# A change to a kernel

A Trainium2 kernel in raw Bass. Each change is traced through the code before it is run; then its result is given, and at the end why.

## The inputs

From the reference program:

~~~python
D_MODEL = 1024
BATCH = 1
SEQ = 2048
DEPTH = 1
CTX_LEN = 256
GRID_W = 64
D_MIX = D_MODEL
CHUNK = 128
EPS = 1e-6
RET_HEADS = 4
RET_WIDTH = D_MIX // 2
RET_DK = RET_WIDTH // RET_HEADS
RET_DV = RET_WIDTH // RET_HEADS
ROPE_BASE = 10000.0
SSD_WIDTH = D_MIX - RET_WIDTH
SSD_HEADDIM = 64
SSD_HEADS = SSD_WIDTH // SSD_HEADDIM
SSD_GROUPS = 2
SSD_HPG = SSD_HEADS // SSD_GROUPS
SSD_STATE = 128
SSD_CONV = 5
SSD_CONV_CH = SSD_WIDTH + 2 * SSD_GROUPS * SSD_STATE
D_PROJ = 4 * RET_WIDTH + SSD_WIDTH + SSD_CONV_CH + 2 * SSD_HEADS
MOE_GROUPS = 4
EXPERTS_PER_GROUP = 8
N_EXPERTS = MOE_GROUPS * EXPERTS_PER_GROUP
TOP_K = 2
D_EXPERT = D_MODEL // 2
MOE_BLOCK = 128
kernel_name = "hybrid_retention_ssd_hmoe_prefix_dit"
~~~

The reference program's inputs, by name, type and shape:

~~~text
x: float32 [1, 2048, 1024]
c: float32 [1, 1024]
ctx: float32 [1, 256, 1024]
c_ctx: float32 [1024]
w_mod: float32 [1, 1024, 6144]
b_mod: float32 [1, 6144]
norm_pre_mix: float32 [1, 1024]
norm_post_mix: float32 [1, 1024]
norm_pre_ffn: float32 [1, 1024]
norm_post_ffn: float32 [1, 1024]
w_in: float32 [1, 1024, 3600]
w_out: float32 [1, 1024, 1024]
ret_decay_f: float32 [1, 4]
ret_decay_b: float32 [1, 4]
ret_gn_w: float32 [1, 512]
ssd_conv_w: float32 [1, 5, 1024]
ssd_conv_b: float32 [1, 1024]
ssd_dt_bias_f: float32 [1, 8]
ssd_dt_bias_b: float32 [1, 8]
ssd_a_log_f: float32 [1, 8]
ssd_a_log_b: float32 [1, 8]
ssd_d: float32 [1, 8]
ssd_norm_w: float32 [1, 512]
moe_w_rg: float32 [1, 1024, 4]
moe_b_rg: float32 [1, 4]
moe_w_re: float32 [1, 4, 1024, 8]
moe_b_re: float32 [1, 4, 8]
moe_w_gate: float32 [1, 32, 1024, 512]
moe_w_up: float32 [1, 32, 1024, 512]
moe_w_down: float32 [1, 32, 512, 1024]
~~~

## The kernel

This version passes the check below. Parts that the changes do not touch are left out, as marked.

~~~python
from contextlib import ExitStack
import numpy as np
import concourse.bass as bass
from concourse import mybir
F32 = mybir.dt.float32
I32 = mybir.dt.int32
F32R = mybir.dt.float32r
U32 = mybir.dt.uint32
ALU = mybir.AluOpType
ACT = mybir.ActivationFunctionType
AX = mybir.AxisListType.X
P = 128
D = 1024
KD = D // P
SEQ = 2048
CTX = 256
NT = (SEQ + CTX) // P
NCT = CTX // P
NL = SEQ // P
RH = 4
RW = 512
SH = 8
SP_ = 64
# ... lines 24 to 37 left out
    def __init__(self, sem, per=1, credit=0):
        self.sem, self.per, self.credit = sem, per, credit
    def at(self, turn, n=None):
        return turn * self.per + (self.credit + (self.per if n is None else n))
class Landing:
    def __init__(self, sems, dmas=1, credit=0):
        self.sems, self.dmas, self.credit = sems, dmas, credit
    def sem(self, slot):
        return self.sems[slot]
    def at(self, use):
        return use * (16 * self.dmas) + (16 * self.dmas + self.credit)
class Kit:
# ... lines 50 to 56 left out
    def counter(self, name, per=1, credit=0):
        return Counter(self.semaphore(name), per, credit)
    def landing(self, name, slots=1, dmas=1, credit=0):
        return Landing([self.semaphore(f"{name}{s}") for s in range(slots)], dmas, credit)
# ... lines 61 to 64 left out
    def sb(self, name, shape, dt=F32, stack=None):
        return (stack or self.keep).enter_context(self.nc.sbuf_tensor(name, shape, dt))
# ... lines 67 to 72 left out
def globals_of(kit):
    return {
        "ident": kit.sb("ident", [P, P]),
        "csil": kit.sb("csil", [P, 2, KD]),
        "cols": kit.sb("cols", [P, 2, KD, 2]),
        "neghalf": kit.sb("neghalf", [P, 16]),
        "eps": kit.sb("eps", [P, 12]),
    }
def mixing_globals_of(kit, st):
# ... lines 82 to 88 stand in the diff
        "Dtot": kit.sb("Dtot", [P, 2, RH], stack=st),
        "sf": kit.sb("sf", [P, 2, 2, 512], stack=st),
    }
def routing_globals_of(kit):
    return {
        "tri": kit.sb("tri", [P, 5, P]),
        "mod": kit.sb("mod", [P, 4, D]),
        "wn": kit.sb("wn", [P, KD]),
        "slots": kit.sb("slots", [P, 2, NL], I32),
        "wtop": kit.sb("wtop", [P, 2, NL]),
# ... lines 99 to 101 left out
def tile_of(dram, t, lo=None, hi=None):
    v = dram[bass.ds(t, 1), :, :] if lo is None else dram[bass.ds(t, 1), :, lo:hi]
    return v.rearrange("o p f -> p (o f)")
def modulation(nc, kit, io, g, dram):
    NMOD = 4
    with ExitStack() as st:
# ... lines 108 to 115 left out
        both = kit.sb("both", [P, KD, P], stack=st)
# ... lines 117 to 132 left out
        def _(sp):
            for n, src in enumerate((io["c"].rearrange("a d -> (a d)"), io["c_ctx"])):
                sp.dma_start(ccol[:, n, :], src.rearrange("(k p) -> p k", p=P), allow_slow_non_contiguous=True).then_inc(c_in.sem(0), 16)
            sp.dma_start(ncol[:, :], io["norm_pre_mix"].rearrange("o (k p) -> p (o k)", p=P), allow_slow_non_contiguous=True).then_inc(n_in.sem(0), 16)
            sp.dma_start(g["ident"][:, :], io["ident"]).then_inc(n_in.sem(0), 16)
# ... lines 138 to 184 left out
                m = nc.tensor.transpose(colT[:, b // 4, b % 4], shift_scale[:, b * P:(b + 1) * P], g["ident"][:, :])
# ... lines 186 to 217 left out
def projection(nc, kit, io, g, dram):
    NGR = NT // 2
    HALF = KD * 512 // 2
    NB = 6
# ... lines 222 to 234 left out
    with ExitStack() as st:
# ... lines 236 to 243 left out
        tok = kit.sb("tok", [P, 2, 3 * 512], stack=st)
# ... lines 245 to 259 left out
        ssq = kit.counter("x_ssq", 2)
        rstd = kit.counter("x_rstd", 2)
# ... lines 262 to 333 left out
                        sp.dma_start(tile_of(dram["tok"], pair * 2 + j, first + lo, first + hi), tok[:, j, lo:hi]).then_inc(tok_out.sem(j), 16)
# ... lines 335 to 370 left out
        def _(act):
# ... lines 372 to 378 left out
            def modulate(t, s, j, ctx):
# ... lines 380 to 383 left out
                for k in range(KD):
                    m = nc.scalar.activation(hraw[:, k], xT[:, k], ACT.Identity,
                                             bias=g["cols"][:, 0, k, c:c + 1], scale=g["cols"][:, 1, k, c:c + 1])
# ... lines 387 to 424 left out
        def _(pe):
# ... lines 426 to 432 left out
                    m = nc.tensor.transpose(xT[:, k], xn[:, j, k * P:(k + 1) * P], g["ident"][:, :])
# ... lines 434 to 439 left out
            def products(t, p, turn, s, ctx, o):
                c, j = OUTS[p][o]
                bank = acc[:, o % NB]
# ... lines 443 to 476 left out
        def _(dve):
# ... lines 478 to 495 left out
            def turned(t, turn, j, n, o):
# ... lines 497 to 537 left out
def convolution(nc, kit, io, g, dram):
# ... lines 539 to 542 left out
    with ExitStack() as st:
# ... lines 544 to 549 left out
        bias = kit.sb("dt_bias", [P, 2, SH], stack=st)
# ... lines 551 to 558 left out
        lg = kit.sb("lg", [P, 2, RH], stack=st)
        dec = kit.sb("ret_decay", [P, 2, RH], stack=st)
# ... lines 561 to 563 left out
        nrow = kit.sb("nrow", [P, 3, D], stack=st)
        acc = kit.ps("dt_sums", [P, 2, 512], st)
        rows = kit.ps("mod_rows", [P, 2, 512], st)
        m_in = kit.landing("mod_small_in", dmas=4)
        wm_in = kit.landing("wmod_rest_in", 2)
        spread = kit.counter("c_lat_spread")
# ... lines 570 to 576 stand in the diff
        u_out = kit.landing("conv_out", 2, dmas=2, credit=32)
        padded = kit.counter("conv_padded", 6)
        tap = kit.counter("conv_tap", CONV, credit=CONV)
        silu = kit.counter("conv_silu", 1, credit=1)
        dstep = kit.counter("dt_step", 20)
# ... lines 582 to 586 left out
        def _(sp):
            for s in range(2):
                sp.sem_inc(u_out.sem(s), u_out.credit)
            one = small_in.sem(0)
            for k in range(CONV):
                sp.dma_start(cw[:, k], io["ssd_conv_w"][0, k, :].rearrange("(c p) -> p c", p=P), allow_slow_non_contiguous=True).then_inc(one, 16)
            sp.dma_start(cb[:], io["ssd_conv_b"].rearrange("o (c p) -> p (o c)", p=P), allow_slow_non_contiguous=True).then_inc(one, 16)
            for n, d in enumerate("fb"):
                sp.dma_start(bias[:, n], io[f"ssd_dt_bias_{d}"].to_broadcast([P, SH])).then_inc(one, 16)
                sp.dma_start(alog[:, n], io[f"ssd_a_log_{d}"].to_broadcast([P, SH])).then_inc(one, 16)
                sp.dma_start(dec[:, n], io[f"ret_decay_{d}"].to_broadcast([P, RH])).then_inc(one, 16)
# ... lines 598 to 604 stand in the diff
            sp.wait_ge(padded.sem, padded.at(0))
            def load(t, use, s):
                sp.wait_ge(tap.sem, tap.at(t - 2 + 1, 0))
                src = tile_of(dram["ch"], t)
                sp.dma_start(u[:, s, 2:2 + CTX], src[:, 0:CTX]).then_inc(u_in.sem(s), 16)
                sp.dma_start(u[:, s, LAT + 2:LAT + 2 + SEQ], src[:, CTX:CTX + SEQ]).then_inc(u_in.sem(s), 16)
            def store(t, use, s):
                sp.wait_ge(silu.sem, silu.at(t))
                dst = tile_of(dram["u"], t)
# ... lines 614 to 627 left out
        def _(pool):
# ... lines 629 to 631 left out
            pool.wait_ge(small_in.sem(0), small_in.at(0))
            pool.wait_ge(raw_in.sem(0), raw_in.at(0))
            for n, src in enumerate(("norm_post_mix", "norm_pre_ffn", "norm_post_ffn")):
                pool.dma_start(nrow[:, n, :], io[src].to_broadcast([P, D])).then_inc(m_in.sem(0), 16)
            pool.dma_start(bm[:], io["b_mod"][:, 4 * 512:].to_broadcast([P, NMOD * 512])).then_inc(m_in.sem(0), 16)
# ... lines 637 to 640 left out
            nc.gpsimd.tensor_scalar(nrow[:], nrow[:], float(D) ** 0.5, None, ALU.mult).then_inc(gained.sem, 1)
            pool.wait_ge(gained.sem, 1)
            done = 1
            for t in range(NMOD):
# ... lines 645 to 648 left out
                row, half = t // 2, slice(t % 2 * 512, (t % 2 + 1) * 512)
                part = g["mod"][:, row, half]
                nc.gpsimd.tensor_tensor(part, part, bm[:, t * 512:(t + 1) * 512], ALU.add).then_inc(gained.sem, 1)
# ... lines 652 to 666 left out
                    m = nc.tensor.matmul(acc[:, 0, t * 16:(t + 1) * 16], dtc[:, t * P:(t + 1) * P], g["ident"][0:32, n * 16:(n + 1) * 16], start=(n == 0), stop=(n == 1))
# ... lines 668 to 773 left out
def heads(v, n):
    return v.unsqueeze(2).to_broadcast([P, v.shape[1], n])
def tile_row(t4, t, k):
    return t4[:, bass.ds(t, 1), k, :].rearrange("p o h -> p (o h)")
def states(nc, kit, io, g, dram):
    TURNS = NT + NCT
    with ExitStack() as st:
        kv = kit.sb("s_kv", [P, 4, D], stack=st)
        uc = kit.sb("s_u", [P, 4, 6, P], stack=st)
        kd = kit.sb("s_kd", [P, 2, 512], stack=st)
        xw = kit.sb("s_xw", [P, 2, 512], stack=st)
        bt = kit.sb("s_bt", [P, 2, SG * P], stack=st)
        sb = kit.sb("s_sb", [P, 2, 2, 512], stack=st)
# ... lines 787 to 793 left out
        turned = kit.counter("s_transposed", 2, credit=8)
        bts = kit.counter("s_b_ready", 1, credit=2)
        kds = kit.counter("s_k_decayed", 1, credit=4)
        xws = kit.counter("s_x_weighted", 1, credit=2)
        dec_r = kit.counter("s_ret_decayed")
        dec = kit.counter("s_ssd_decayed")
        ups = kit.counter("s_update_ready", 1, credit=4)
        news = kit.counter("s_state_ready", 2, credit=4)
# ... lines 802 to 812 left out
        def _(sp):
            def load(t, ring, use, s, tile, back, state, stored):
                n = ring[1]
                sp.wait_ge(ups.sem, ups.at(t - 4))
                sp.wait_ge(kds.sem, kds.at(t - 4))
                sp.dma_start(kv[:, n], tile_of(dram["tok"], tile, 512, 3 * 512)).then_inc(kv_in.sem(n), 16)
                sp.wait_ge(turned.sem, turned.at(t - 4))
                sp.dma_start(uc[:, n], dram["u"][0:6, :, bass.ds(tile * P, P)].rearrange("c p t -> p c t")).then_inc(u_in.sem(n), 16)
# ... lines 821 to 831 left out
                                                heads(g["Dk"][:, int(back)], P), ALU.mult).then_inc(kds.sem, 1)
# ... lines 833 to 837 left out
        def _(pe):
            pe.sem_inc(turned.sem, turned.credit)
            pe.sem_inc(ups.sem, ups.credit)
            def body(t, ring, use, s, tile, back, state, stored):
# ... lines 842 to 844 left out
                    m = nc.tensor.transpose(xT[:, s, c * P:(c + 1) * P], uc[:, ring[1], c], g["ident"][:, :])
                m.then_inc(turned.sem, 1)
                pe.wait_ge(bts.sem, bts.at(t - 2))
                for c in range(SG):
                    m = nc.tensor.transpose(bT[:, s, c * P:(c + 1) * P], uc[:, ring[1], 4 + c], g["ident"][:, :])
                m.then_inc(turned.sem, 1)
                pe.wait_ge(kds.sem, kds.at(t))
                pe.wait_ge(news.sem, news.at(t - 2))
                for h in range(RH):
                    nc.tensor.matmul(up[:, s, 0, h * P:(h + 1) * P], kd[:, s, h * P:(h + 1) * P], kv[:, ring[1], 512 + h * P:512 + (h + 1) * P], start=True, stop=True)
                pe.wait_ge(xws.sem, xws.at(t))
# ... lines 856 to 858 left out
                m.then_inc(ups.sem, 1)
            turns(pe, body)
        @block.scalar
        def _(act):
            act.sem_inc(bts.sem, bts.credit)
            def body(t, ring, use, s, tile, back, state, stored):
                if stored:
                    act.wait_ge(news.sem, news.at(t - 1))
                    act.dma_start(tile_of(dram["sb"], tile), state[:, s].rearrange("p a b -> p (a b)")).then_inc(s_out.sem(s), 16)
                act.wait_ge(turned.sem, turned.at(t, 2))
                act.wait_ge(ups.sem, ups.at(t - 2))
                nc.scalar.activation(bt[:, s], bT[:, s, 0:SG * P], ACT.Copy).then_inc(bts.sem, 1)
            turns(act, body)
            for s in range(2):
                act.wait_ge(s_out.sem(s), 16 * NL // 2)
        @block.vector
        def _(dve):
            dve.sem_inc(xws.sem, xws.credit)
            dve.sem_inc(news.sem, news.credit)
            def body(t, ring, use, s, tile, back, state, stored):
                dve.wait_ge(turned.sem, turned.at(t, 1))
                dve.wait_ge(ups.sem, ups.at(t - 2))
                nc.vector.tensor_tensor(xw[:, s].rearrange("p (h e) -> p h e", h=SH), xT[:, s].rearrange("p (h e) -> p h e", h=SH),
                                                heads(tile_row(g["E"], tile, 4 if back else 1), SP_), ALU.mult).then_inc(xws.sem, 1)
                dve.wait_ge(zero.sem, zero.at(0))
                dve.wait_ge(news.sem, news.at(t - 1))
                nc.vector.tensor_tensor(sd[:, 0].rearrange("p (h e) -> p h e", h=RH), state[:, s, 0].rearrange("p (h e) -> p h e", h=RH),
                                                heads(g["Dtot"][:, int(back)], P), ALU.mult).then_inc(dec_r.sem, 1)
                dve.wait_ge(dec_r.sem, dec_r.at(t))
                dve.wait_ge(dec.sem, dec.at(t))
                dve.wait_ge(ups.sem, ups.at(t))
                if stored:
                    dve.wait_ge(s_out.sem(1 - s), s_out.at(use - 1 if s else use - 2))
                for n in (1, 0):
                    nc.vector.tensor_tensor(state[:, 1 - s, n], sd[:, n], up[:, s, n], ALU.add).then_inc(news.sem, 1)
# ... lines 894 to 900 stand in the diff
        qd = kit.sb("m_qd", [P, 2, 512], stack=st)
        xs = kit.sb("m_xs", [P, 512], stack=st)
        bt = kit.sb("m_bt", [P, SG * P], stack=st)
        kd = kit.sb("m_kd", [P, 512], stack=st)
        xw = kit.sb("m_xw", [P, 512], stack=st)
        dav = kit.sb("m_dav", [P, 2, SH * P], stack=st)
        sT = kit.sb("m_sT", [P, 512], stack=st)
# ... lines 908 to 914 stand in the diff
        yr = kit.sb("m_yr", [P, 512], stack=st)
# ... lines 916 to 924 stand in the diff
        y_out = kit.landing("m_y_out", 2, credit=16)
        turned = kit.counter("m_transposed", 4, credit=4)
        left = kit.counter("m_transposed_copied", 4, credit=4)
        qdec = kit.counter("m_q_decayed", 2, credit=2)
        davs = kit.counter("m_da_spread", 2, credit=2)
        kds = kit.counter("m_k_decayed", 1, credit=1)
        xws = kit.counter("m_x_weighted", 1, credit=1)
        prod = kit.counter("m_products", 3, credit=3)
        exps = kit.counter("m_decays_exp", 1, credit=1)
        sTs = kit.counter("m_scores_decayed", 1, credit=1)
        spreads = kit.counter("m_steps_spread", 1)
        gate = kit.counter("m_decays_gated", 2, credit=2)
        yret = kit.counter("m_y_ret", 1, credit=1)
        yssd = kit.counter("m_y_ssd", 2, credit=2)
        upr = kit.counter("m_ret_update_ready", 1, credit=1)
# ... lines 940 to 951 stand in the diff
        yssdn = kit.counter("m_ssd_normed", 1, credit=1)
        w_out_in = kit.landing("w_out_in", dmas=KD)
        block = st.enter_context(nc.Block())
        def turns(eng, body):
            body(-1, -1, 1)
            with eng.Fori(0, NL // 2 - 1) as i:
                for s in range(2):
                    body(i * 2 + s, i, s)
            for s in range(2):
                body(NL - 2 + s, NL // 2 - 1, s)
        def there(t):
            return not isinstance(t, int) or 0 <= t < NL
        def by(v, n):
            return v.rearrange("p (h e) -> p h e", h=n)
        @block.sync
        def _(sp):
# ... lines 968 to 994 stand in the diff
                nc.gpsimd.tensor_tensor(by(dav[:, d], SH), g["tri"][:, 2 * d].unsqueeze(1).to_broadcast([P, SH, P]),
                                        heads(tile_row(g["dd"], t + NCT, 2 + d), P), ALU.mult).then_inc(davs.sem, 1)
            def body(t, use, s):
                if there(t + 1):
                    spread(t + 1, 0)
                if there(t):
                    pool.wait_ge(stats.sem, stats.at(t))
# ... lines 1002 to 1026 stand in the diff
            for x in (turned, prod, yret, yssd, upr, ups):
                pe.sem_inc(x.sem, x.credit)
            ident = g["ident"][:, :]
# ... lines 1030 to 1036 stand in the diff
                    m = nc.tensor.transpose(bank[:, b, c * P:(c + 1) * P], src(c), ident)
                m.then_inc(turned.sem, 1)
            def body(t, use, s):
                n, nuse = 1 - s, use + s
                if there(t):
# ... lines 1042 to 1064 stand in the diff
                        for c in range(SG):
                            m = nc.tensor.matmul(bank[:, b, c * 256:(c + 1) * 256], uc[:, s, 6 + c], state[:, c * 256:(c + 1) * 256], start=True, stop=True)
                    m.then_inc(yssd.sem, 1)
                    pe.wait_ge(xws.sem, xws.at(t))
                    pe.wait_ge(left.sem, left.at(t, 4))
                    pe.wait_ge(gate.sem, gate.at(t))
                    for c in range(SG):
# ... lines 1072 to 1079 stand in the diff
                    turn(t + 1, n, 2, lambda c: uc[:, n, c], 4)
                    turn(t + 1, n, 3, lambda c: uc[:, n, 4 + c], SG)
                    pe.wait_ge(news.sem, news.at(t, 1))
                    for h in range(RH):
                        m = nc.tensor.matmul(bank[:, 4, h * P:(h + 1) * P], qk[:, 1, h * P:(h + 1) * P], qk[:, 0, h * P:(h + 1) * P], start=True, stop=True)
                    m.then_inc(prod.sem, 1)
                    pe.wait_ge(news.sem, news.at(t))
                    for c in range(SG):
                        m = nc.tensor.matmul(bank[:, 7, c * P:(c + 1) * P], uc[:, n, 4 + c], uc[:, n, 6 + c], start=True, stop=True)
                    m.then_inc(prod.sem, 1)
                    pe.wait_ge(davs.sem, davs.at(t + 1))
                    pe.wait_ge(ysum.sem, ysum.at(t, 2))
                    for half in range(2):
                        for d in range(2):
                            m = nc.tensor.matmul(bank[:, 5 + half], g["tri"][:, 1 + 2 * d], dav[:, d, half * 512:(half + 1) * 512], start=(d == 0), stop=(d == 1))
                    m.then_inc(prod.sem, 1)
# ... lines 1096 to 1102 stand in the diff
                for h in range(SH):
                    m = nc.scalar.activation(G[:, h], g["tri"][:, 0], ACT.Identity,
                                             scale=g["dd"][:, bass.ds(t + NCT, 1), 0, h:h + 1].rearrange("p a b -> p (a b)"),
                                             bias=g["dd"][:, bass.ds(t + NCT, 1), 1, h:h + 1].rearrange("p a b -> p (a b)"))
                m.then_inc(spreads.sem, 1)
# ... lines 1108 to 1121 stand in the diff
                    nc.scalar.activation(bt[:], bank[:, 3, 0:SG * P], ACT.Copy).then_inc(left.sem, 1)
                if there(t):
                    act.wait_ge(ssd_gated.sem, ssd_gated.at(t))
                    nc.scalar.activation(sq[:], t1[:], ACT.Square, accum_out=rs[:, 4:5]).then_inc(ssq.sem, 1)
                if there(t + 1):
# ... lines 1127 to 1132 stand in the diff
            turns(act, body)
            for s in range(2):
# ... lines 1135 to 1142 stand in the diff
                    dve.wait_ge(spreads.sem, spreads.at(t))
                    dve.wait_ge(exps.sem, exps.at(t))
                    nc.vector.tensor_tensor(L[:], L[:], G[:], ALU.mult).then_inc(gate.sem, 1)
                    dve.wait_ge(gate.sem, gate.at(t, 1))
                    dve.wait_ge(prod.sem, prod.at(t, 2))
                    nc.vector.tensor_tensor(L[:].rearrange("p (c r) n -> p c r n", c=SG), L[:].rearrange("p (c r) n -> p c r n", c=SG),
                                            bank[:, 7, 0:SG * P].rearrange("p (c n) -> p c n", c=SG).unsqueeze(2).to_broadcast([P, SG, SH // SG, P]), ALU.mult).then_inc(gate.sem, 1)
                    dve.wait_ge(yret.sem, yret.at(t))
                    for h in range(RH):
                        m = nc.vector.bn_stats(bn[:, h], bank[:, 0, h * P:(h + 1) * P])
                    m.then_inc(stats.sem, 1)
                    dve.wait_ge(stats.sem, stats.at(t, 1))
                    dve.wait_ge(upr.sem, upr.at(t))
                    dve.wait_ge(dec.sem, dec.at(t))
                    nc.vector.tensor_tensor(g["sf"][:, 1 - s, 0], sd[:, 0], bank[:, 4], ALU.add).then_inc(news.sem, 1)
# ... lines 1158 to 1198 stand in the diff
        w = g["w_out"]
        wh = kit.sb("r_w_high", [P, KD, D], F32R, stack=st)
        wl = kit.sb("r_w_low", [P, KD, D], F32R, stack=st)
        wr = kit.sb("r_wr", [P, KD, NG + NE], stack=st)
        br = kit.sb("r_br", [P, NG + NE], stack=st)
        y = kit.sb("r_y", [P, 2, D], stack=st)
        x = kit.sb("r_x", [P, 2, D], stack=st)
        yT = kit.sb("r_yT", [P, 2, 2, KD, P], F32R, stack=st)
        hT = kit.sb("r_hT", [P, 2, KD, P], stack=st)
        sq = kit.sb("r_sq", [P, D], stack=st)
# ... lines 1209 to 1213 left out
        py = kit.ps("r_py", [P, 2, 2, 512], st)
# ... lines 1215 to 1234 left out
        both = kit.sb("o_both", [P, 2, NE], stack=st)
# ... lines 1236 to 1254 left out
        NA, NB = 15, 8
# ... lines 1256 to 1264 left out
        wsc = kit.counter("r_w_scaled")
# ... lines 1266 to 1270 left out
        prod = kit.counter("r_product")
# ... lines 1272 to 1289 left out
        def there(t):
            return 0 <= t < NL
        @block.sync
        def _(sp):
# ... lines 1294 to 1305 left out
            one = w_l.sem(0)
# ... lines 1307 to 1353 left out
        def _(pe):
            for x_ in (hTt, lgp):
                pe.sem_inc(x_.sem, x_.credit)
            ident = g["ident"][:, :]
# ... lines 1358 to 1447 left out
        def _(dve):
# ... lines 1449 to 1455 left out
            def choose(r):
# ... lines 1457 to 1464 left out
                V.tensor_tensor(l8[:, s, 0:NG], pl[:, 0:NG], br[:, 0:NG], ALU.add).then_inc(lgs.sem, 1)
                V.tensor_tensor(le[:].rearrange("p a b -> p (a b)"), pl[:, NG:NG + NE], br[:, NG:NG + NE], ALU.add).then_inc(lgs.sem, 1)
# ... lines 1467 to 1483 left out
            def place(r):
# ... lines 1485 to 1495 left out
                link(V.tensor_tensor(rank[:], pr[:, 0:NE], first[:], ALU.add))
                link(V.tensor_tensor(wr2[:], oh[:, s], rank[:].unsqueeze(1).to_broadcast([P, 2, NE]), ALU.mult))
                link(V.tensor_reduce(sl[:], wr2[:], AX, ALU.add))
                link(V.tensor_copy(g["slots"][:, :, r], sl[:]))
                if r == NL - 1:
                    link(V.tensor_scalar(nb[:], pr[0:1, NE:2 * NE], 1.0, float(P - 1), ALU.max, ALU.add))
                    link(V.tensor_single_scalar(g["blocks"][:], nb[:], 7, ALU.arith_shift_right))
            def body(t, use, s):
                if there(t + 1):
                    dve.wait_ge(yTh.sem, yTh.at(t + 1))
                    nc.vector.tensor_tensor(yT[:, 1 - s, 1], pT[:], yT[:, 1 - s, 0].bitcast(F32), ALU.subtract).then_inc(yTl.sem, 1)
# ... lines 1507 to 1513 stand in the diff
                if there(t - 1):
                    dve.wait_ge(rstd_x.sem, rstd_x.at(t - 1))
                    dve.wait_ge(h2_out.sem(1 - s), h2_out.at(use + (s - 2)))
                    dve.wait_ge(hTt.sem, hTt.at(t - 3)) if there(t - 3) else None
                    nc.vector.scalar_tensor_tensor(out=h2[:, 1 - s], in0=x1[:, 1 - s], scalar=ss[:, 3:4], in1=g["mod"][:, 2], op0=ALU.mult, op1=ALU.mult).then_inc(h2m.sem, 1)
                    dve.wait_ge(h2m.sem, h2m.at(t - 1))
                    nc.vector.tensor_tensor(h2[:, 1 - s], h2[:, 1 - s], g["mod"][:, 1], ALU.add).then_inc(h2s.sem, 1)
                if there(t):
# ... lines 1522 to 1526 left out
                    dve.wait_ge(x_in.sem(s), x_in.at(use))
                    dve.wait_ge(x1_out.sem(s), x1_out.at(use - 1))
                    if there(t - 2):
                        dve.wait_ge(h2m.sem, h2m.at(t - 2))
                    nc.vector.tensor_tensor(x1[:, s], yn[:], x[:, s], ALU.add).then_inc(x1s.sem, 1)
# ... lines 1532 to 1545 left out
def experts(nc, kit, io, g, dram):
    MAXB = NL
    HALF = THIRD // 2
    with ExitStack() as st:
# ... lines 1550 to 1567 left out
        y_out = kit.landing("e_y_out")
# ... lines 1569 to 1587 left out
        def over_blocks(eng, body, enter=None):
# ... lines 1589 to 1591 left out
            left = eng.alloc_register("e_blocks_left")
            def one(following):
# ... lines 1594 to 1621 left out
        def _(pool):
# ... lines 1623 to 1643 left out
            def load(b, row, following):
                advance(b)
                pool.wait_ge(xTt.sem, xTt.at(b - 1))
                pool.sem_inc(junk.sem, 1)
                pool.dma_start(ids[:], dram["ids"][bass.ds(row, P), :]).then_inc(ids_in.sem(0), 16)
                pool.wait_ge(ids_in.sem(0), ids_in.at(b))
                pool.sem_inc(junk.sem, 1)
                gather()
                scatter(b)
# ... lines 1653 to 1664 left out
        def _(pe):
            for x_ in (xTt, prodG, hTt, prodY):
                pe.sem_inc(x_.sem, x_.credit)
            ident = g["ident"][:, :]
# ... lines 1669 to 1787 left out
def combine(nc, kit, io, g, dram):
    B = 3
    with ExitStack() as st:
# ... lines 1791 to 1799 left out
        ssq = kit.counter("c_ssq")
        eps_added = kit.counter("c_eps_added")
        rstd = kit.counter("c_rstd")
# ... lines 1803 to 1810 left out
        def _(sp):
            def load(t):
                if t >= B:
                    sp.wait_ge(summed.sem, summed.at(t - B))
                for k in range(2):
                    sp.dma_start(yy[:, t % B, k], dram["ys"][k * SEQ + t * P:k * SEQ + (t + 1) * P, :]).then_inc(y_in.sem(t % B), 16)
                if t >= B:
                    sp.wait_ge(outs.sem, outs.at(t - B))
                sp.dma_start(x1[:, t % B], dram["x1"][t]).then_inc(x_in.sem(t % B), 16)
# ... lines 1820 to 1837 left out
        def _(dve):
            def add(t):
# ... lines 1840 to 1858 left out
def program(nc, io):
    kit = Kit(nc)
# ... lines 1861 to 1863 left out
    dram = {
# ... lines 1865 to 1926 left out
    arrays, io = {}, {}
# ... lines 1928 to 1930 left out
        io[name] = nc.dram_tensor(f"in_{name}_dram", a.shape, _mybir.dt.from_np(a.dtype), kind="ExternalInput").ap()
# ... lines 1932 to 1938 left out
~~~

## The check

Each version is built for the chip and then run in the instruction-level simulator with its race detector on. The run must end, and the outputs must be finite and agree with the reference within bounds. A version can fail by a data race, a semaphore race, a deadlock, NaN or inf, wrong values, a read of memory that it has not written, or a refusal by the build. The simulator fills memory that was never written with NaN and refuses most reads of bytes that still belong to an earlier tile.

## Change 1, to the kernel above

~~~diff
--- before.py
+++ after.py
@@ -82,7 +82,6 @@
     return {
         "E": kit.sb("E", [P, NT, 6, SH], stack=st),
         "dd": kit.sb("dd", [P, NT, 4, SH], stack=st),
-        "dskip": kit.sb("dskip", [P, SH], stack=st),
         "DT": kit.sb("DT", [P, RH, P], stack=st),
         "Dq": kit.sb("Dq", [P, 2, RH, P], stack=st),
         "Dk": kit.sb("Dk", [P, 2, RH], stack=st),
@@ -570,7 +569,7 @@
         mrow = kit.counter("mod_rest_acc", 1, credit=2)
         mcopy = kit.counter("mod_rest_left", 1, credit=2)
         gained = kit.counter("mod_rest_gained", 8)
-        small_in = kit.landing("conv_small_in", dmas=18)
+        small_in = kit.landing("conv_small_in", dmas=17)
         raw_in = kit.landing("dt_raw_in")
         dtt = kit.counter("dt_turned")
         u_in = kit.landing("conv_in", 2, dmas=2)
@@ -598,7 +597,6 @@
             sp.dma_start(g["tri"][:], io["tri"]).then_inc(one, 16)
             sp.dma_start(rel[:], io["rel"]).then_inc(one, 16)
             sp.dma_start(relk[:], io["relk"]).then_inc(one, 16)
-            sp.dma_start(g["dskip"][:], io["ssd_d"].to_broadcast([P, SH])).then_inc(one, 16)
             sp.dma_start(g["wn"][:, 0:4], io["ret_gn_w"].rearrange("o (k p) -> p (o k)", p=P), allow_slow_non_contiguous=True).then_inc(one, 16)
             sp.dma_start(g["wn"][:, 4:8], io["ssd_norm_w"].rearrange("o (k p) -> p (o k)", p=P), allow_slow_non_contiguous=True).then_inc(one, 16)
             sp.dma_start(dtc[:], dram["dt"]).then_inc(raw_in.sem(0), 16)
@@ -894,7 +892,10 @@
             turns(dve, body)
 def mixing(nc, kit, io, g, dram):
     with ExitStack() as st:
-        tok = kit.sb("m_tok", [P, 2, 5 * 512], stack=st)
+        qkt = kit.sb("m_qk_tokens", [P, 2, 2 * 512], stack=st)
+        tok = kit.sb("m_tok", [P, 2, 3 * 512], stack=st)
+        skip = kit.sb("m_skip", [P, 4, P], stack=st)
+        dcol = kit.sb("m_skip_by_channel", [P, 4], stack=st)
         uc = kit.sb("m_u", [P, 2, NCH, P], stack=st)
         sb = kit.sb("m_sb", [P, 2, 2, 512], stack=st)
         qk = kit.sb("m_qk", [P, 2, 512], stack=st)
@@ -908,7 +909,6 @@
         L = kit.sb("m_L", [P, SH, P], stack=st)
         G = kit.sb("m_G", [P, SH, P], stack=st)
         sd = kit.sb("m_sd", [P, 2, 512], stack=st)
-        xd = kit.sb("m_xd", [P, 512], stack=st)
         t1 = kit.sb("m_t1", [P, 512], stack=st)
         t2 = kit.sb("m_t2", [P, 512], stack=st)
         t3 = kit.sb("m_t3", [P, 512], stack=st)
@@ -916,9 +916,13 @@
         bn = kit.sb("m_bn", [P, RH, 6], stack=st)
         mv = kit.sb("m_mv", [P, RH, 2], stack=st)
         rs = kit.sb("m_rs", [P, 8], stack=st)
+        nm = kit.sb("m_minus_mean", [P, RH], stack=st)
         sq = kit.sb("m_sq", [P, 512], stack=st)
         yc = kit.sb("m_y", [P, 2, D], stack=st)
         bank = kit.ps("m_bank", [P, 8, 512], st)
+        qk_in = kit.landing("m_qk_in", 2)
+        d_in = kit.landing("m_skip_in", dmas=2)
+        skips = kit.counter("m_skip_spread", 4)
         tok_in = kit.landing("m_tok_in", 2)
         u_in = kit.landing("m_u_in", 2)
         sb_in = kit.landing("m_sb_in", 2)
@@ -940,12 +944,12 @@
         ups = kit.counter("m_ssd_update_ready", 1, credit=1)
         dec = kit.counter("m_state_decayed", 2, credit=2)
         news = kit.counter("m_state_ready", 2, credit=2)
-        skip = kit.counter("m_skip_ready", 1, credit=1)
+        nms = kit.counter("m_minus_mean_ready")
         stats = kit.counter("m_head_stats", 2)
         rstd = kit.counter("m_rstd", 2)
         eps_added = kit.counter("m_eps_added", 2)
         yrs = kit.counter("m_ret_normed", 2, credit=2)
-        ysum = kit.counter("m_ssd_summed", 5, credit=5)
+        ysum = kit.counter("m_ssd_summed", 4, credit=4)
         ssq = kit.counter("m_ssd_ssq", 1, credit=1)
         ssd_gated = kit.counter("m_ssd_gated", 1, credit=1)
         ret_gated = kit.counter("m_ret_gated", 1, credit=1)
@@ -968,27 +972,36 @@
             for s in range(2):
                 sp.sem_inc(y_out.sem(s), y_out.credit)
             def load(t, use, s, tile):
-                sp.wait_ge(ups.sem, ups.at(t - 2))
+                sp.wait_ge(turned.sem, turned.at(t - 2, 2))
+                sp.wait_ge(kds.sem, kds.at(t - 2))
+                issue_qk(s, tile)
                 sp.wait_ge(yssd.sem, yssd.at(t - 2))
+                issue_u(s, tile)
+                sp.wait_ge(upr.sem, upr.at(t - 2))
                 sp.wait_ge(ssd_gated.sem, ssd_gated.at(t - 2))
                 sp.wait_ge(ret_gated.sem, ret_gated.at(t - 2))
-                issue(t, use, s, tile)
-            def issue(t, use, s, tile):
+                issue_tok(s, tile)
+            def issue_qk(s, tile):
+                sp.dma_start(qkt[:, s], tile_of(dram["tok"], tile, 0, 2 * 512)).then_inc(qk_in.sem(s), 16)
+            def issue_u(s, tile):
                 sp.dma_start(uc[:, s], dram["u"][:, :, bass.ds(tile * P, P)].rearrange("c p t -> p c t")).then_inc(u_in.sem(s), 16)
-                sp.dma_start(tok[:, s], tile_of(dram["tok"], tile, 0, 5 * 512)).then_inc(tok_in.sem(s), 16)
                 sp.dma_start(sb[:, s].rearrange("p a b -> p (a b)"), tile_of(dram["sb"], tile)).then_inc(sb_in.sem(s), 16)
+            def issue_tok(s, tile):
+                sp.dma_start(tok[:, s], tile_of(dram["tok"], tile, 2 * 512, 5 * 512)).then_inc(tok_in.sem(s), 16)
+            for half in range(2):
+                sp.dma_start(dcol[half * 64:half * 64 + 64, :], io["ssd_d"].rearrange("o (c h) -> o h c", h=2)[:, half].to_broadcast([64, 4]), allow_slow_non_contiguous=True).then_inc(d_in.sem(0), 16)
             for s in range(2):
-                issue(s, 0, s, NCT + s)
+                issue_qk(s, NCT + s)
+                issue_u(s, NCT + s)
+                issue_tok(s, NCT + s)
             for k in range(KD):
                 sp.dma_start(g["w_out"][:, k], io["w_out"][0, k * P:(k + 1) * P, :]).then_inc(w_out_in.sem(0), 16)
-            with sp.Fori(0, NL // 2 - 1) as i:
-                for s in range(2):
-                    t = i * 2 + (2 + s)
-                    load(t, i + 1, s, t + NCT)
+            for t in range(2, NL):
+                load(t, t // 2, t % 2, t + NCT)
             sp.wait_ge(w_out_in.sem(0), w_out_in.at(0))
         @block.gpsimd
         def _(pool):
-            for x in (davs, kds, dec, skip, ssd_gated, ret_gated):
+            for x in (davs, kds, dec, ssd_gated, ret_gated):
                 pool.sem_inc(x.sem, x.credit)
             def spread(t, d):
                 pool.wait_ge(prod.sem, prod.at(t - 1))
@@ -1002,25 +1015,23 @@
                     rstd_root(nc, g, pool, eps_added, t, 1, rs[:, 0:4], mv[:, :, 1], 1).then_inc(rstd.sem, 1)
                 if there(t + 1):
                     spread(t + 1, 1)
-                    pool.wait_ge(tok_in.sem(1 - s), tok_in.at(use + s))
+                    pool.wait_ge(qk_in.sem(1 - s), qk_in.at(use + s))
                     pool.wait_ge(upr.sem, upr.at(t))
-                    nc.gpsimd.tensor_tensor(by(kd[:], RH), by(tok[:, 1 - s, 512:1024], RH), heads(g["Dk"][:, 0], P), ALU.mult).then_inc(kds.sem, 1)
+                    nc.gpsimd.tensor_tensor(by(kd[:], RH), by(qkt[:, 1 - s, 512:1024], RH), heads(g["Dk"][:, 0], P), ALU.mult).then_inc(kds.sem, 1)
                 if there(t):
                     pool.wait_ge(yrs.sem, yrs.at(t, 2))
                     pool.wait_ge(y_out.sem(s), y_out.at(use - 1))
-                    nc.gpsimd.tensor_tensor(yc[:, s, 0:512], yr[:], tok[:, s, 3 * 512:4 * 512], ALU.mult).then_inc(ret_gated.sem, 1)
-                    pool.wait_ge(ysum.sem, ysum.at(t, 5))
+                    pool.wait_ge(tok_in.sem(s), tok_in.at(use))
+                    nc.gpsimd.tensor_tensor(yc[:, s, 0:512], yr[:], tok[:, s, 512:1024], ALU.mult).then_inc(ret_gated.sem, 1)
+                    pool.wait_ge(ysum.sem, ysum.at(t, 4))
                     pool.wait_ge(yssdn.sem, yssdn.at(t - 1))
-                    nc.gpsimd.tensor_tensor(t1[:], t3[:], tok[:, s, 4 * 512:5 * 512], ALU.mult).then_inc(ssd_gated.sem, 1)
+                    nc.gpsimd.tensor_tensor(t1[:], t3[:], tok[:, s, 1024:1536], ALU.mult).then_inc(ssd_gated.sem, 1)
                     pool.wait_ge(ssq.sem, ssq.at(t))
                     rstd_root(nc, g, pool, eps_added, t, 2, rs[:, 5:6], rs[:, 4:5], 512).then_inc(rstd.sem, 1)
                 if there(t + 1):
                     pool.wait_ge(news.sem, news.at(t))
                     nc.gpsimd.tensor_tensor(by(sd[:, 0], RH), by(g["sf"][:, 1 - s, 0], RH), heads(g["Dtot"][:, 0], P), ALU.mult).then_inc(dec.sem, 1)
                     nc.gpsimd.tensor_tensor(by(sd[:, 1], SH), by(g["sf"][:, 1 - s, 1], SH), heads(tile_row(g["E"], t + (1 + NCT), 2), SP_), ALU.mult).then_inc(dec.sem, 1)
-                    pool.wait_ge(left.sem, left.at(t + 1, 3))
-                    pool.wait_ge(ysum.sem, ysum.at(t))
-                    nc.gpsimd.tensor_tensor(by(xd[:], SH), by(xs[:], SH), heads(g["dskip"][:], SP_), ALU.mult).then_inc(skip.sem, 1)
             turns(pool, body)
         @block.tensor
         def _(pe):
@@ -1030,7 +1041,7 @@
             def turn(t, s, n, src, count):
                 b, which = 2 + n % 2, n + 1
                 if n >= 2:
-                    pe.wait_ge(left.sem, left.at(t, which - 2))
+                    pe.wait_ge(left.sem, left.at(t, 2 if n == 2 else 1))
                 else:
                     pe.wait_ge(left.sem, left.at(t - 1, which + 2))
                 for c in range(count):
@@ -1042,23 +1053,24 @@
                     pe.wait_ge(sTs.sem, sTs.at(t))
                     pe.wait_ge(qdec.sem, qdec.at(t))
                     pe.wait_ge(sb_in.sem(s), sb_in.at(use))
+                    pe.wait_ge(tok_in.sem(s), tok_in.at(use))
                     pe.wait_ge(news.sem, news.at(t - 1))
                     pe.wait_ge(yrs.sem, yrs.at(t - 1))
                     for h in range(RH):
                         e = slice(h * P, (h + 1) * P)
-                        nc.tensor.matmul(bank[:, 0, e], sT[:, e], tok[:, s, 1024 + h * P:1024 + (h + 1) * P], start=True, stop=False)
+                        nc.tensor.matmul(bank[:, 0, e], sT[:, e], tok[:, s, e], start=True, stop=False)
                         nc.tensor.matmul(bank[:, 0, e], qd[:, 0, e], g["sf"][:, s, 0, e], start=False, stop=False)
                         m = nc.tensor.matmul(bank[:, 0, e], qd[:, 1, e], sb[:, s, 0, e], start=False, stop=True)
                     m.then_inc(yret.sem, 1)
                     pe.wait_ge(kds.sem, kds.at(t))
                     for h in range(RH):
                         e = slice(h * P, (h + 1) * P)
-                        m = nc.tensor.matmul(bank[:, 4, e], kd[:, e], tok[:, s, 1024 + h * P:1024 + (h + 1) * P], start=True, stop=True)
+                        m = nc.tensor.matmul(bank[:, 4, e], kd[:, e], tok[:, s, e], start=True, stop=True)
                     m.then_inc(upr.sem, 1)
                 if there(t + 1):
-                    pe.wait_ge(tok_in.sem(n), tok_in.at(nuse))
+                    pe.wait_ge(qk_in.sem(n), qk_in.at(nuse))
                     for which in range(2):
-                        turn(t + 1, n, which, lambda h: tok[:, n, which * 512 + h * P:which * 512 + (h + 1) * P], RH)
+                        turn(t + 1, n, which, lambda h: qkt[:, n, which * 512 + h * P:which * 512 + (h + 1) * P], RH)
                 if there(t):
                     pe.wait_ge(exps.sem, exps.at(t))
                     for b, state in ((5, g["sf"][:, s, 1]), (6, sb[:, s, 1])):
@@ -1072,8 +1084,11 @@
                         m = nc.tensor.matmul(bank[:, 7, c * 256:(c + 1) * 256], bt[:, c * P:(c + 1) * P], xw[:, c * 256:(c + 1) * 256], start=True, stop=True)
                     m.then_inc(ups.sem, 1)
                     pe.wait_ge(ysum.sem, ysum.at(t - 1))
-                    for h in range(SH):
-                        m = nc.tensor.matmul(bank[:, 1, h * SP_:(h + 1) * SP_], L[:, h], xs[:, h * SP_:(h + 1) * SP_], start=True, stop=True)
+                    pe.wait_ge(skips.sem, skips.at(0))
+                    for c in range(4):
+                        nc.tensor.matmul(bank[:, 1, c * P:(c + 1) * P], uc[:, s, c], skip[:, c], start=True, stop=False)
+                        for h in (2 * c, 2 * c + 1):
+                            m = nc.tensor.matmul(bank[:, 1, h * SP_:(h + 1) * SP_], L[:, h], xs[:, h * SP_:(h + 1) * SP_], start=False, stop=(h % 2 == 1))
                     m.then_inc(yssd.sem, 1)
                 if there(t + 1):
                     pe.wait_ge(u_in.sem(n), u_in.at(nuse))
@@ -1096,7 +1111,7 @@
             turns(pe, body)
         @block.scalar
         def _(act):
-            for x in (left, exps, ssq):
+            for x in (left, exps, ssq, yrs, yssdn):
                 act.sem_inc(x.sem, x.credit)
             def steps(t):
                 act.wait_ge(gate.sem, gate.at(t - 1, 1))
@@ -1108,14 +1123,21 @@
             def body(t, use, s):
                 if there(t + 1):
                     steps(t + 1)
-                    for n in range(2):
-                        act.wait_ge(turned.sem, turned.at(t + 1, n + 1))
-                        act.wait_ge(prod.sem, prod.at(t, 1))
-                        act.wait_ge(qdec.sem, qdec.at(t))
-                        nc.scalar.activation(qk[:, n], bank[:, 2 + n], ACT.Copy).then_inc(left.sem, 1)
+                    act.wait_ge(turned.sem, turned.at(t + 1, 2))
+                    act.wait_ge(prod.sem, prod.at(t, 1))
+                    nc.scalar.activation(qk[:, 1], bank[:, 3], ACT.Copy).then_inc(left.sem, 1)
+                    act.wait_ge(qdec.sem, qdec.at(t + 1))
+                    nc.scalar.activation(qk[:, 0], bank[:, 2], ACT.Copy).then_inc(left.sem, 1)
+                if there(t):
+                    act.wait_ge(nms.sem, nms.at(t))
+                    act.wait_ge(ret_gated.sem, ret_gated.at(t - 1))
+                    for h in range(RH):
+                        m = nc.scalar.activation(yr[:, h * P:(h + 1) * P], bank[:, 0, h * P:(h + 1) * P], ACT.Identity, bias=nm[:, h:h + 1], scale=rs[:, h:h + 1])
+                        if h % 2:
+                            m.then_inc(yrs.sem, 1)
+                if there(t + 1):
                     act.wait_ge(turned.sem, turned.at(t + 1, 3))
                     act.wait_ge(yssd.sem, yssd.at(t))
-                    act.wait_ge(skip.sem, skip.at(t))
                     nc.scalar.activation(xs[:], bank[:, 2], ACT.Copy).then_inc(left.sem, 1)
                     act.wait_ge(turned.sem, turned.at(t + 1, 4))
                     act.wait_ge(ups.sem, ups.at(t))
@@ -1127,6 +1149,9 @@
                     act.wait_ge(prod.sem, prod.at(t + 1))
                     nc.scalar.activation(L[:].rearrange("p h n -> p (h n)"), bank[:, 5:7].rearrange("p a b -> p (a b)"), ACT.Exp).then_inc(exps.sem, 1)
                 if there(t):
+                    act.wait_ge(rstd.sem, rstd.at(t, 2))
+                    act.wait_ge(y_out.sem(s), y_out.at(use - 1))
+                    nc.scalar.activation(yc[:, s, 512:D], t1[:], ACT.Copy, scale=rs[:, 5:6]).then_inc(yssdn.sem, 1)
                     act.wait_ge(ret_gated.sem, ret_gated.at(t))
                     act.wait_ge(yssdn.sem, yssdn.at(t))
                     act.dma_start(tile_of(dram["y"], t + NCT), yc[:, s]).then_inc(y_out.sem(s), 16)
@@ -1135,8 +1160,11 @@
                 act.wait_ge(y_out.sem(s), y_out.at(NL // 2 - 1))
         @block.vector
         def _(dve):
-            for x in (qdec, xws, sTs, gate, news, yrs, ysum, yssdn):
+            for x in (qdec, xws, sTs, gate, news, ysum):
                 dve.sem_inc(x.sem, x.credit)
+            dve.wait_ge(d_in.sem(0), d_in.at(0))
+            for c in range(4):
+                nc.vector.tensor_scalar(skip[:, c], g["ident"][:, :], dcol[:, c:c + 1], None, ALU.mult).then_inc(skips.sem, 1)
             def body(t, use, s):
                 if there(t):
                     tile = t + NCT
@@ -1158,41 +1186,33 @@
                     for h in range(RH):
                         m = nc.vector.bn_aggr(mv[:, h], bn[:, h])
                     m.then_inc(stats.sem, 1)
+                if there(t + 1):
+                    dve.wait_ge(turned.sem, turned.at(t + 1, 1))
+                    dve.wait_ge(yret.sem, yret.at(t))
+                    for d in range(2):
+                        nc.vector.tensor_tensor(qd[:, d], bank[:, 2], g["Dq"][:, d].rearrange("p h n -> p (h n)"), ALU.mult).then_inc(qdec.sem, 1)
+                if there(t):
+                    dve.wait_ge(rstd.sem, rstd.at(t, 1))
+                    dve.wait_ge(yrs.sem, yrs.at(t - 1))
+                    nc.vector.scalar_tensor_tensor(out=nm[:], in0=mv[:, :, 0], scalar=-1.0, in1=rs[:, 0:4], op0=ALU.mult, op1=ALU.mult).then_inc(nms.sem, 1)
                     dve.wait_ge(yssd.sem, yssd.at(t, 1))
                     dve.wait_ge(ssd_gated.sem, ssd_gated.at(t - 1))
                     nc.vector.tensor_tensor(by(t3[:], SH), by(bank[:, 5], SH), heads(tile_row(g["E"], tile, 0), SP_), ALU.mult).then_inc(ysum.sem, 1)
                     nc.vector.tensor_tensor(by(t2[:], SH), by(bank[:, 6], SH), heads(tile_row(g["E"], tile, 3), SP_), ALU.mult).then_inc(ysum.sem, 1)
                     dve.wait_ge(ups.sem, ups.at(t))
                     nc.vector.tensor_tensor(g["sf"][:, 1 - s, 1], sd[:, 1], bank[:, 7], ALU.add).then_inc(news.sem, 1)
-                    dve.wait_ge(rstd.sem, rstd.at(t, 1))
-                    dve.wait_ge(ret_gated.sem, ret_gated.at(t - 1))
-                    for h in range(RH):
-                        m = nc.vector.tensor_scalar(yr[:, h * P:(h + 1) * P], bank[:, 0, h * P:(h + 1) * P], mv[:, h, 0:1], rs[:, h:h + 1], ALU.subtract, ALU.mult)
-                        if h % 2:
-                            m.then_inc(yrs.sem, 1)
+                    dve.wait_ge(ysum.sem, ysum.at(t, 2))
+                    nc.vector.tensor_tensor(t3[:], t3[:], t2[:], ALU.add).then_inc(ysum.sem, 1)
                     dve.wait_ge(yssd.sem, yssd.at(t, 2))
-                    dve.wait_ge(ysum.sem, ysum.at(t, 1))
+                    dve.wait_ge(ysum.sem, ysum.at(t, 3))
                     nc.vector.tensor_tensor(t3[:], t3[:], bank[:, 1], ALU.add).then_inc(ysum.sem, 1)
-                    dve.wait_ge(ysum.sem, ysum.at(t, 3))
-                    dve.wait_ge(skip.sem, skip.at(t))
-                    nc.vector.tensor_tensor(t2[:], t2[:], xd[:], ALU.add).then_inc(ysum.sem, 1)
-                    dve.wait_ge(ysum.sem, ysum.at(t, 4))
-                    nc.vector.tensor_tensor(t3[:], t3[:], t2[:], ALU.add).then_inc(ysum.sem, 1)
                 if there(t + 1):
                     tile = t + (1 + NCT)
-                    dve.wait_ge(left.sem, left.at(t + 1, 1))
-                    dve.wait_ge(yret.sem, yret.at(t))
-                    for d in range(2):
-                        nc.vector.tensor_tensor(qd[:, d], qk[:, 0], g["Dq"][:, d].rearrange("p h n -> p (h n)"), ALU.mult).then_inc(qdec.sem, 1)
                     dve.wait_ge(left.sem, left.at(t + 1, 3))
                     dve.wait_ge(ups.sem, ups.at(t))
                     nc.vector.tensor_tensor(by(xw[:], SH), by(xs[:], SH), heads(tile_row(g["E"], tile, 1), SP_), ALU.mult).then_inc(xws.sem, 1)
                     dve.wait_ge(prod.sem, prod.at(t + 1, 1))
                     nc.vector.tensor_tensor(sT[:], bank[:, 4], g["DT"][:].rearrange("p h n -> p (h n)"), ALU.mult).then_inc(sTs.sem, 1)
-                if there(t):
-                    dve.wait_ge(rstd.sem, rstd.at(t, 2))
-                    dve.wait_ge(y_out.sem(s), y_out.at(use - 1))
-                    nc.vector.tensor_scalar(yc[:, s, 512:D], t1[:], rs[:, 5:6], 512.0 ** 0.5, ALU.mult, ALU.mult).then_inc(yssdn.sem, 1)
             turns(dve, body)
 def residual(nc, kit, io, g, dram):
     with ExitStack() as st:
@@ -1507,7 +1527,7 @@
                 if isinstance(t, int) and t == -1:
                     for k in range(KD + 1):
                         if k < KD:
-                            nc.vector.tensor_scalar(w[:, k], w[:, k], g["wn"][:, k:k + 1], None, ALU.mult).then_inc(wsc.sem, 1)
+                            nc.vector.tensor_scalar(w[:, k], w[:, k], g["wn"][:, k:k + 1], 1.0 if k < 4 else 512.0 ** 0.5, ALU.mult, ALU.mult).then_inc(wsc.sem, 1)
                         if k:
                             dve.wait_ge(whs.sem, whs.at(k - 1))
                             nc.vector.tensor_tensor(wl[:, k - 1], w[:, k - 1], wh[:, k - 1].bitcast(F32), ALU.subtract).then_inc(wls.sem, 1)
~~~

### Trace

1. The hunks, in order.
 - Globals: `dskip` goes. Convolution: `small_in` 18→17 and the `ssd_d` DMA goes.
 - Mixing buffers: `tok` splits into `qkt` (q,k) and `tok` (v and two gates); `skip`, `dcol`, `nm` are added and `xd` goes. New semaphores are `qk_in`, `d_in`, `skips`, `nms`; the `skip` counter goes; `ysum` falls to 4.
 - SP: loads split in three, two `dcol` DMAs, static loop over t.
 - Pool: renamed reads, `xd` product gone.
 - PE: waits in `turn`, new `tok_in`/`qk_in` waits, bank 1 gains diagonal matmuls.
 - ACT: k copied before q; now owns `yr` (bank 0) and the ssd half of `yc`.
 - DVE: builds `skip`, reads q from bank 2, makes `nm`, regroups the sums.
 - Residual: `w` rows for k≥4 gain 512**0.5.

2. Space and counts. Old `tok` was 2·2560·4 = 20480 B; new `qkt` 8192 + `tok` 12288 = 20480 B. `skip` 2048 replaces `xd` 2048. `dcol` and `nm` add 32 B while `dskip` frees 32 B, so the sum of the tensors' sizes does not grow. The `small_in` DMAs are 5 taps + cb + 6 + tri, rel, relk + 2 wn = 17, which matches.

3. Skip values. `"o (c h) -> o h c", h=2` with `[:, half]` gives `ssd_d[2c+half]` on partitions 64·half to 64·half+63. Channel p of chunk c belongs to head 2c+p//64, so `dcol` is right. `skip[:, c]` is ident times that column; `uc[:, s, c]` is channels × tokens, so lhsT.T@rhs yields tokens × channels with D·x. `d_in.at(0)` = 32, from two DMAs of 16. `skips.at(0)` = 4, from four increments. Both are produced before their first use.

4. Does the bank 1 accumulation survive? For c=0, `start=True` writes columns 0–127 and sets their bits; heads 0 and 1 with `start=False` then add on 0–63 and 64–127. For c=1 the start clears the bits of the whole bank, but the Trainium skill's PSUM page states that bits, not data, are cleared, and group 0 is already finished. No matmul returns to older columns. `stop=(h % 2 == 1)` marks only the second half; that page gives `last_mm` no observable effect, and the bank's group is closed before the next start. A stricter build check of group shapes is not shown.

5. PSUM banks 2 and 3. ACT's first `left` is k (bank 3), its second q (bank 2). x goes into bank 2 after `left.at(t, 2)`, b into bank 3 after `left.at(t, 1)`: the right numbers for the swapped order. DVE now also reads bank 2. ACT waits `qdec.at(t + 1)` before its own bank 2 copy, so the two readers never meet, and left 2 implies that DVE has finished. The next q waits left 3 of the previous tile (x copied). While DVE reads bank 2, PE writes k into bank 3, a different bank.

6. `qk` and `qd`. ACT overwrites `qk` after `prod.at(t,1)`, the last PE read; DVE no longer reads it. The score matmul follows the x turn, which waited left 2, hence both copies. `qd` is rewritten after `yret.at(t)`, the last read.

7. Load reuse. `qkt` is read by PE transposes and by Pool's `kd`; SP waits `turned.at(t-2,2)` and `kds`. `uc` and `sb` are last read before the second `yssd` increment, now including `uc[:, s, c]`; `yssd.at(t-2)` needs both increments. PE completes matmuls in order, as the TensorE page says. `tok` is read by yret, upr and both Pool gates; `upr`, `ssd_gated` and `ret_gated` are awaited. Waiters on each landing semaphore have passed before its next DMA: PE and Pool pass `tok_in` before upr and ret_gated. Tile 2 in slot 0 uses value 32 with use=1; tile 15 in slot 1 uses 128 with use=7.

8. Bank 0 and `yr`. ACT waits `nms.at(t)`. DVE makes `nm` after rstd 1, which follows `stats` and hence bn_stats, so the two engines do not share bank 0 at once. PE's next write waits `yrs.at(t-1)`, now raised by ACT; the credit moved with it. Value: x·rs + (−mean·rs), as before. Could `rs[:,0:4]` be overwritten under ACT? Pool needs `stats(t)`, which needs yret(t), which needs yrs(t−1). The same chain frees `mv`. `nm` itself waits `yrs.at(t - 1)`, and `yr` waits `ret_gated.at(t - 1)`.

9. The ssd tail. `ysum` increments are t3, t2, t3+t2, t3+bank 1: four. PE's `ysum.at(t, 2)` still means that banks 5 and 6 are read; `ysum.at(t-1)` means all four, bank 1 included. Pool waits 4. `xd`'s removal takes away the `left` and `ysum` waits on Pool, whose only product was `xd`, and the `skip` waits on ACT and DVE. `xs` is rewritten after `yssd.at(t)`, which also implies `xws`, because PE waited xws earlier.

10. `yc` on ACT. `t1` is read by Square and by the scaled Copy; Pool rewrites it only after `yssdn.at(t-1)`, now from ACT. `rs[:,5:6]` is rewritten after ssq(t+1), itself after ssd_gated(t+1) and so yssdn(t). The missing 512**0.5 is restored in `w` for k=4..7, exactly the ssd rows; `wl` and `wh` follow the scaled `w`. Pointer scale and bias are ordinary ACTIVATE operands.

11. Could the new order cycle? Body(−1): ACT needs gate 1 (credit 2), prod 1 (credit 3), then qdec 4; DVE supplies that after `turned.at(0,1)` = 5 and `yret.at(-1)` = 1 (credit). PE's q turn needs left 3 of 4 credits. Its x turn needs `left.at(0,2)` = 6 and b needs 5; both arrive.

12. Middle trip t. PE: yret, upr, q, k. DVE: stats, qd. Pool: rstd 1, since it needs only prod(t) and stats(t). DVE: nm; ACT: yr. PE reaches yssd 1, ups, yssd 2 from exps(t), xws(t), gate(t), ysum(t−1), all independent of ACT's current body. DVE finishes ysum 4 without ACT's later steps. ACT's xs and bt follow; Pool gates; ACT squares; Pool roots; ACT waits prod(t+1), which rests on davs(t+1) issued early and ysum 2; then rstd 2 and the store. At t=15 the t+1 parts vanish and nothing waits on them. No cycle appears.

13. Weighing. No fault was found. The riskiest accesses are DVE's direct read of bank 2, closed by `act.wait_ge(qdec.sem, qdec.at(t + 1))` ahead of the second `left`, and the split-width accumulation in bank 1, closed by the written-bit rule. The leftover doubt is a builder or simulator check of that group. The forecast is that the version should pass.

Verdict before the run: it passes the check (chance of passing: 83 in 100).

### Result

The version passed the check. It also gave the right result on a Trainium2 chip.

## Why change 1 passed

A near version failed with a data race:

~~~text
PsumBankConflict: PSUM bank conflict (core 0): DVE READ(m_bank) and the earlier Activation READ(m_bank) both use PSUM bank 2, partitions 0-31, and nothing orders them: the earlier instruction is Activation instruction #542 and engine DVE is only synchronized with Activation instructions through #533.
Prior Instruction I-5770 : ACT Activation wait:S[m_products]>=1 out=[dt.float32@m_qk_set:[[1024, 128], [1, 512]]] in=[dt.float32@m_bank_set+1024:[[4096, 128], [1, 512]], 0, 1, 0] func=ActivationFunctionType.Copy  update:S[m_transposed_copied]++1
[cut]
~~~

From that version to this one:

~~~diff
--- before.py
+++ after.py
@@ -1042,7 +1042,5 @@
                 b, which = 2 + n % 2, n + 1
                 if n >= 2:
-                    pe.wait_ge(left.sem, left.at(t, which - 2))
-                    if n == 2:
-                        pe.wait_ge(qdec.sem, qdec.at(t))
+                    pe.wait_ge(left.sem, left.at(t, 2 if n == 2 else 1))
                 else:
                     pe.wait_ge(left.sem, left.at(t - 1, which + 2))
@@ -1126,8 +1124,9 @@
                 if there(t + 1):
                     steps(t + 1)
-                    for n in range(2):
-                        act.wait_ge(turned.sem, turned.at(t + 1, n + 1))
-                        act.wait_ge(prod.sem, prod.at(t, 1))
-                        nc.scalar.activation(qk[:, n], bank[:, 2 + n], ACT.Copy).then_inc(left.sem, 1)
+                    act.wait_ge(turned.sem, turned.at(t + 1, 2))
+                    act.wait_ge(prod.sem, prod.at(t, 1))
+                    nc.scalar.activation(qk[:, 1], bank[:, 3], ACT.Copy).then_inc(left.sem, 1)
+                    act.wait_ge(qdec.sem, qdec.at(t + 1))
+                    nc.scalar.activation(qk[:, 0], bank[:, 2], ACT.Copy).then_inc(left.sem, 1)
                 if there(t):
                     act.wait_ge(nms.sem, nms.at(t))
~~~

The easiest place to break was bank 2. The change makes DVE read the transposed q there directly, `nc.vector.tensor_tensor(qd[:, d], bank[:, 2], ...)`, while ACT copies the same bank into `qk[:, 0]`. Both become ready once PE has raised `turned`, and neither needs the other's data.

The line that separates them is `act.wait_ge(qdec.sem, qdec.at(t + 1))`. For tile 0 it waits for 0 + 2 + 2 = 4, so both DVE reads have finished before ACT starts. PE's x transpose then needs `left.at(t, 2)`, the q copy, and so comes after both readers.

The near version had no such wait on ACT. It instead put `pe.wait_ge(qdec.sem, qdec.at(t))` in front of the x transpose, which keeps PE from overwriting bank 2 too early but does not order its two readers. The message names an Activation read at `m_bank_set+1024`, which is element 2 × 512, bank 2, written to `m_qk_set`; its wait `S[m_products]>=1` is `prod.at(t, 1)` at t = -1. The DVE side is the `qd` product, the only DVE read of bank 2 in the mixing code.

The deciding rule is in the message and in the Trainium skill's PSUM page: two engines may not use one bank and quadrant at once, reads included. That page reports the ScalarE and VectorE read pair as a real chip error; no chip run of the near version is shown.

The trace in hindsight. The forecast was right, and step 5 decided it: the `qdec.at(t + 1)` wait stands before ACT's bank 2 copy, so "the two readers never meet". The near version's failure is exactly that meeting.

The recounts hold: 17 `small_in` DMAs, `d_in.at(0)` = 32, `qdec.at(0)` = 4, `left.at(0,2)` = 6, and 32 and 128 for the reused slots.

The pass settles the doubt in steps 4 and 13 for the builder and simulator: a start over one 128-column chunk followed by two 64-column accumulations is accepted. The separate chip run also gave the right result.

To carry over. When a change makes a second engine read a PSUM bank that another engine already reads, check that one reader waits for the other; a wait that only guards the next writer of the bank does not order the two reads.
